# A change to a kernel

A Trainium2 kernel in raw Bass. Each change is traced through the code before it is run; then its result is given, and at the end why.

## The inputs

From the reference program:

~~~python
D_MODEL = 1024
BATCH = 1
SEQ = 512
DEPTH = 1
HEAD_DIM = 64
SWA_Q_HEADS = 8
SWA_KV_HEADS = 2
SWA_GROUP = SWA_Q_HEADS // SWA_KV_HEADS
WINDOW = 128
DIFF_HEADS = 4
DIFF_V_DIM = 2 * HEAD_DIM
SWA_WIDTH = SWA_Q_HEADS * HEAD_DIM
DIFF_WIDTH = DIFF_HEADS * DIFF_V_DIM
MIX_WIDTH = SWA_WIDTH + DIFF_WIDTH
QA_COLS = SWA_Q_HEADS * HEAD_DIM
KA_COLS = SWA_KV_HEADS * HEAD_DIM
VA_COLS = SWA_KV_HEADS * HEAD_DIM
QB_COLS = DIFF_HEADS * 2 * HEAD_DIM
KB_COLS = DIFF_HEADS * 2 * HEAD_DIM
VB_COLS = DIFF_HEADS * DIFF_V_DIM
IN_COLS = QA_COLS + KA_COLS + VA_COLS + QB_COLS + KB_COLS + VB_COLS
IN_SPLITS = (QA_COLS, QA_COLS + KA_COLS, QA_COLS + KA_COLS + VA_COLS,
             QA_COLS + KA_COLS + VA_COLS + QB_COLS,
             QA_COLS + KA_COLS + VA_COLS + QB_COLS + KB_COLS)
Q_BLOCK = 128
D_FF = 4 * D_MODEL
CONV_WIDTH = 3
EPS = 1e-6
N_HEADS = 16
ATTN_WIDTH = N_HEADS * HEAD_DIM
KV_LATENT = 128
IDX_HEADS = 8
IDX_DIM = 64
TOPK_MAX = 256
RNN_WIDTH = 1024
def setup_inputs(seed=0):
    out = dict(first_inputs(seed))
    for name, value in second_inputs(seed + 1).items():
        if name != "x":
            out[name + "_2"] = value
    return out
def setup_inputs(seed=0):
    import zlib
    import numpy as np
    out = dict(_drawn_inputs(seed))
    spreads = {}
    factors = {'diff_lq1': 8.0,
     'conv_b': 2.714,
     'norm_gain_2': 6.655,
     'b_merge_2': 37.799,
     'kv_norm_gain_2': 8.0,
     'idx_ln_gain_2': 8.0,
     'idx_ln_bias_2': 8.0,
     'conv_b_2': 24.26,
     'b_rg_a_2': 64.0,
     'b_rg_x_2': 64.0,
     'final_norm_gain_2': 31.111}
    for name, (base, spread) in spreads.items():
        noise = np.random.default_rng([zlib.crc32(name.encode()), seed]).standard_normal(out[name].shape)
        drawn = base * np.exp(spread * noise) if base else spread * noise
        out[name] = __import__('jax').numpy.asarray(drawn.astype(out[name].dtype))
    for name, factor in factors.items():
        out[name] = (out[name] * factor).astype(out[name].dtype)
    return out
~~~

## The kernel

This version passes the check below. Parts that the changes do not touch are left out, as marked.

~~~python
from contextlib import ExitStack
import concourse.bass as bass
from concourse import mybir
F32 = mybir.dt.float32
F32R = mybir.dt.float32r
I32 = mybir.dt.int32
ALU = mybir.AluOpType
ACT = mybir.ActivationFunctionType
AX_X = mybir.AxisListType.X
P = 128
S = 512
D = 1024
DC = D // P
NB = S // P
# ... lines 15 to 54 left out
def build(nc, panels, xT, cols_in, lamv_in, wi_in, rgw_in, uk_in, uv_in, outT):
    spill = nc.dram_tensor("x2_spill", (P, DC, S), F32, kind="Internal").ap()
    with ExitStack() as ctx:
# ... lines 58 to 68 left out
        XH = at("XH", [P, DC, S], 16, F32R)
        XL = at("XL", [P, DC, S], 32, F32R)
# ... lines 71 to 115 left out
        MD = at("MD", [P, 1152], 166)
# ... lines 117 to 141 left out
        PG = ctx.enter_context(nc.psum_tensor("PG", [P, 4, S], F32))
        PX = ctx.enter_context(nc.psum_tensor("PX", [P, 4, S], F32))
        BANKS = {"n2": [PX[:, 1, :], PX[:, 0, :], PX[:, 2, :], PG[:, 1, :], PX[:, 3, :], PG[:, 0, :]],
                 "n4": [PX[:, 0, :], PX[:, 1, :], PX[:, 2, :], PX[:, 3, :], PG[:, 0, :], PG[:, 1, :]]}
        for banks in BANKS.values():
            banks += banks[:2]
        TURN = {"n2": 0, "n4": 1}
# ... lines 149 to 178 left out
        SSB = small(NB)
        MSV = small(NB)
        MSR = small(NB)
        RTK = small(3 * NB)
# ... lines 183 to 197 left out
        dve_step = sem("dve_step")
        named = {}
        def once(name):
            if name not in named:
                named[name] = sem(name)
            return named[name]
# ... lines 204 to 223 left out
            sp.dma_start(RAW[:, 1, :], panels[1]).then_inc(raw_in[1], 16)
            sp.dma_start(LV[:], lamv_in).then_inc(loaded_lam, 16)
            with sp.Fori(1, NPANELS // 2) as i:
                for s in range(2):
                    sp.wait_ge(w_lo, i * 2 + (s - 1))
                    sp.dma_start(RAW[:, s, :], panels[bass.ds(i * 2 + s, 1), :, :].rearrange("a p n -> p (a n)"))\
                        .then_inc(raw_in[s], 16)
            for k in range(4):
                sp.wait_ge(once("out_ready"), 2 * k + 2)
                sp.dma_start(outT.rearrange("(c p) n -> p c n", p=P)[:, 2 * k:2 * k + 2, :], SQ2[:, 2 * k:2 * k + 2, :])\
                    .then_inc(stored, 16)
            sp.wait_ge(stored, 64)
        @block.gpsimd
        def _(pool):
            pool.memset(O1024[:], 1.0 / 1024).then_inc(consts, 1)
            pool.memset(IDN[:], 0.0).then_inc(consts, 1)
            pool.wait_ge(consts, 2)
            pool.affine_select(out=IDN[:], in_=IDN[:], compare_op=ALU.not_equal, fill=1.0, base=0,
                               pattern=[[-1, P]], channel_multiplier=1).then_inc(consts, 1)
            dist_i = PD[0][:, 0, :]
            pool.iota(EC[:].bitcast(I32), pattern=[[-1, S]], base=(NB - 1) * P, channel_multiplier=1).then_inc(consts, 1)
            pool.wait_ge(consts, 4)
            pool.tensor_copy(dist_i, EC[:].bitcast(I32)).then_inc(consts, 1)
            pool.wait_ge(consts, 5)
            pool.affine_select(out=EC[:], in_=dist_i, compare_op=ALU.is_ge, fill=FAR,
                               base=(NB - 1) * P, pattern=[[-1, S]], channel_multiplier=1).then_inc(consts, 1)
            pool.wait_ge(consts, 6)
            pool.affine_select(out=PD[1][:, 0, 0:256], in_=EC[:, 2 * P:], compare_op=ALU.is_ge, fill=FAR,
                               base=-1, pattern=[[1, 256]], channel_multiplier=-1).then_inc(consts, 1)
            pool.memset(O512[:], 1.0 / 512).then_inc(consts, 1)
            pool.memset(O128[:], 1.0 / 128).then_inc(consts, 1)
            for p in range(2, NPANELS):
                if LO_ON_DVE[p]:
                    continue
                s = p % 2
                pool.wait_ge(w_hi, p + 1)
                if LO_ON_DVE[p - 1]:
                    pool.wait_ge(w_lo, p)
                for q in range(4):
                    piece = slice(512 * q, 512 * q + 512)
                    ins = pool.tensor_tensor(WL[:, s].rearrange("p a b -> p (a b)")[:, piece], RAW[:, s, piece],
                                             WH[:, s].rearrange("p a b -> p (a b)")[:, piece].bitcast(F32), ALU.subtract)
# ... lines 266 to 272 stand in the diff
                order = [(m, c) for m in range(2) for c in range(DC)]
                if ready is not None:
                    order = [(m, c) for c in range(DC) for m in range(2)]
                for m, c in order:
                    if ready is not None and m == 0:
                        pe.wait_ge(ready[0], ready[1] + c + 1)
                    ms = slice(m * P, (m + 1) * P)
                    o = PG[:, 2 * s + m, :]
                    pe.matmul(o, WH[:, s, c, ms], xh[:, c, :], start=(c == 0), stop=False)
                    pe.matmul(o, WH[:, s, c, ms], xl[:, c, :], start=False, stop=False)
# ... lines 283 to 288 stand in the diff
                if piece == 0:
                    pe.wait_ge(w_lo, p + 1)
                    pe.wait_ge(evac, p - 1)
                passes = [(m, c, w, x) for m in range(2) for c in range(DC) for w, x in ((WH, XH), (WH, XL), (WL, XH))]
                for n in range(6 * piece, 6 * piece + 6):
                    m, c, w, x = passes[n]
                    mm = pe.matmul(PG[:, 2 * s + m, :], w[:, s, c, m * P:(m + 1) * P], x[:, c, :],
# ... lines 296 to 306 stand in the diff
            def mean_square(name, parts, bank=1, warm=0):
                for k, (signal, value, tile) in enumerate(parts):
                    if warm and k == 2:
                        keep_warm(8)
                    pe.wait_ge(signal, value)
                    mm = pe.matmul(PX[:, bank, :], O1024[:], tile, start=(k == 0), stop=(k == len(parts) - 1))
                mm.then_inc(once(name + "_sum"), 1)
            def keep_warm(n):
                for _ in range(n):
                    pe.matmul(PX[:, 3, 0:P], O1024[:], O1024[:], start=True, stop=True)
            def gemm_sums(name, norm, src, xh=XH, xl=XL, ready=None):
                gemm(name, xh, xl, ready)
                acc, sq = once(norm + "_acc"), once(norm + "_sq")
                mean_square(norm, [(acc, 1, src[:, 0, :]), (acc, 1, src[:, 1, :]), (sq, 4, src[:, 6, :]), (sq, 4, src[:, 7, :])],
                            warm=1)
                if name != "out2":
# ... lines 323 to 331 stand in the diff
                pe.wait_ge(w_lo, p + 1)
                if half == 0:
                    pe.wait_ge(evac, p - 2)
                for t in range(NB):
                    o = PG[:, (t + 2) % NB, :] if f else PX[:, t, :]
                    ts = slice(t * P, (t + 1) * P)
                    for c in range(4):
                        wh, wl = (w[:, p % 2].rearrange("p a b -> p (a b)")[:, c * S:(c + 1) * S] for w in (WH, WL))
                        ah, al = (a[:, q % 2, 4 * half + c, ts] for a in (AH, AL))
                        pe.matmul(o, ah, wh, start=(half == 0 and c == 0), stop=False)
                        pe.matmul(o, al, wh, start=False, stop=False)
                        mm = pe.matmul(o, ah, wl, start=False, stop=(half == 1 and c == 3))
                    if half == 1 and t < NB - 1:
                        mm.then_inc(once("dn_tile"), 1)
                mm.then_inc(panel_done, 1)
            def turn_back(norm, y, c, tiles):
                for t in tiles:
                    o = BANKS[norm][c][:, t * P:(t + 1) * P]
                    src = y[:, t, c * P:(c + 1) * P]
                    mm = pe.matmul(o, src, DG[:, t, :], start=True, stop=True)
                if NB - 1 in tiles:
                    mm.then_inc(once("tok_turned"), 1)
            def turn_all(norm, y, last_out):
                pe.wait_ge(once("tok_factor"), 4 * TURN[norm] + 2)
                for c in range(4):
                    turn_back(norm, y, c, (0, 1))
                pe.wait_ge(once("tok_factor"), 4 * TURN[norm] + 3)
                for c in range(4):
                    turn_back(norm, y, c, (2,))
                turn_back(norm, y, 4, (0, 1, 2))
                last_out()
                turn_back(norm, y, 5, (0, 1, 2))
                pe.wait_ge(once("tok_factor"), 4 * TURN[norm] + 4)
                for c in range(6):
                    turn_back(norm, y, c, (3,))
            def turn_rest(norm, y, new):
                def chunk_done(c):
                    pe.wait_ge(once(new), c + 1)
                    turn_back(norm, y, 6 + c, range(NB))
                return chunk_done
            pe.wait_ge(consts, 3)
            pe.wait_ge(raw_in[0], 16)
# ... lines 374 to 380 left out
            def fill_piece(n):
                k, piece = divmod(n, 8)
                m, quarter = divmod(piece, 4)
# ... lines 384 to 391 left out
                for c in (2 * quarter, 2 * quarter + 1):
                    for w, x in ((WH, XH), (WH, XL), (WL, XH)):
                        mm = pe.matmul(PX[:, 2, :], w[:, s, c, m * P:(m + 1) * P], x[:, c, :],
                                       start=(c == 0 and w is WH and x is XH), stop=(c == DC - 1 and w is WL))
# ... lines 396 to 401 left out
            def out_pass(o, p, t, c, c0, xh_first=False):
                s = p % 2
                wh, wl = (w[:, s].rearrange("p a b -> p (a b)")[:, (c - c0) * S:(c - c0 + 1) * S] for w in (WH, WL))
                xh, xl = (x[:, c, t * P:(t + 1) * P] for x in (XH, XL))
                pe.matmul(o, xh, wh, start=(c == c0), stop=False)
                pe.matmul(o, xl, wh, start=False, stop=False)
                return pe.matmul(o, xh, wl, start=False, stop=(c == c0 + 3))
# ... lines 409 to 548 left out
            turn_all("n2", Y4, lambda: pe.wait_ge(evac, FIRST["out1"][0] + 4))
            def unit_turn(pre, src, u, qb, maps):
# ... lines 551 to 553 left out
                for m in range(maps):
                    for kb in range(qb + 1):
                        mm = pe.transpose(PX[:, m, kb * P:(kb + 1) * P], src[u % 3][:, m, kb * P:(kb + 1) * P], IDN[:])
                mm.then_inc(once(pre + "_turned"), 1)
            gemm_norm("up0", "n3", SQY, "x2_split", chunk_done=turn_rest("n2", Y4, "x2_new"))
            gemm("up1")
            for q, nxt in enumerate(["up2", "up3", None, None]):
# ... lines 561 to 563 left out
                if nxt:
                    gemm(nxt)
            turn_all("n4", F4, lambda: pe.wait_ge(evac, FIRST["dn3"][0] + 4))
            def w_idx():
                pe.wait_ge(once("wi_split"), 2)
                for c in range(DC):
                    o = PX[0:8, 0, :]
                    pe.matmul(o, WIH[:, c, :], XH[:, c, :], start=(c == 0), stop=False)
                    pe.matmul(o, WIL[:, c, :], XH[:, c, :], start=False, stop=False)
                    mm = pe.matmul(o, WIH[:, c, :], XL[:, c, :], start=False, stop=(c == DC - 1))
# ... lines 574 to 588 left out
            gemm_norm("in2a", "n5", SQF, "x3_split", {1: w_idx, 2: kv_sums, 3: ln_sums, 4: turns},
                      turn_rest("n4", F4, "x3_new"))
# ... lines 591 to 603 left out
            gemm("xr")
            p0 = FIRST["rg"][0]
            pe.wait_ge(loaded_b2, 48)
            for t in range(4):
# ... lines 608 to 614 left out
                one_panel(p0 + 2 * t, p0 % 2)
                one_panel(p0 + 2 * t + 1, (p0 + 1) % 2)
            gemm("wr", RH, RL, ready=(once("rg_lo"), 0))
            def filler(u):
                k, piece = divmod(u, 8)
                m, quarter = divmod(piece, 4)
# ... lines 621 to 629 left out
                for c in (2 * quarter, 2 * quarter + 1):
                    for w, x in ((WH, XH), (WH, XL), (WL, XH)):
                        mm = pe.matmul(PX[:, 2, :], w[:, s, c, m * P:(m + 1) * P], x[:, c, :],
                                       start=(c == 0 and w is WH and x is XH), stop=(c == DC - 1 and w is WL))
# ... lines 634 to 672 left out
            one_panel(FIRST["ga"][0], FIRST["ga"][0] % 2)
# ... lines 674 to 698 left out
            for k in range(1, 4):
                one_panel(FIRST["mga"][0] + k, (FIRST["mga"][0] + k) % 2)
            gemm("ap", RH, OLO, ready=(once("o_split"), 0))
            gemm_sums("out2", "n6", GA, ready=(once("m_split"), 0))
        @block.scalar
        def _(act):
            step_ = Count(act_step)
# ... lines 706 to 721 left out
            def hi_squares(name, norm, dst, src):
                p0 = FIRST[name][0]
                for k in range(4):
# ... lines 725 to 728 left out
                    act.activation(dst[:, 2 * k:2 * k + 2, :], src[:, 2 * k:2 * k + 2, :], ACT.Square)\
                        .then_inc(once(norm + "_sq"), 1)
            def factor(name, dst, bank=1, count=1):
# ... lines 732 to 734 left out
                step_(act.activation(dst, PX[:, bank, :], ACT.Ln, bias=EPST))
                act.wait_ge(act_step, step_.n)
                act.activation(dst, dst, ACT.Exp, scale=-0.5).then_inc(once(name + "_r"), 1)
            def half_squares(norm, y, t, f, dump):
                act.activation(dump[:, 4 * f + t, :], y[:, t, f * S:(f + 1) * S], ACT.Square,
                               accum_out=(SSB if f else SSA)[:, t:t + 1]).then_inc(once("tok_sum"), 1)
            def token_factors(norm, y, last_out, dump, ahead):
                for t in range(NB):
                    if t < 3:
                        act.wait_ge(once("tok_y"), 3 * TURN[norm] + t + 1)
                    else:
                        act.wait_ge(*last_out)
                    half_squares(norm, y, t, 1, dump)
                    if t == 0:
                        act.wait_ge(once("tok_half"), TURN[norm] + 1)
                    act.wait_ge(once("tok_sum"), 8 * TURN[norm] + 5 + t)
                    act.activation(MSR[:, t:t + 1], SSB[:, t:t + 1], ACT.Sqrt, bias=MSV[:, t:t + 1], scale=1.0 / 1024)\
                        .then_inc(once("tok_root"), 1)
                hi_ahead(ahead)
            def squares(name, dst, src):
                for k in range(4):
                    act.activation(dst[:, 2 * k:2 * k + 2, :], src[:, 2 * k:2 * k + 2, :], ACT.Square)\
                        .then_inc(once(name + "_sq"), 1)
            def split(name, ready, src, cname=None, dst=XH, tiles=range(DC)):
                for c in tiles:
                    if ready is not None:
                        act.wait_ge(once(ready), c + 1)
                    if cname is None:
                        act.activation(dst[:, c, :], src[:, c, :], ACT.Copy).then_inc(once(name), 1)
                    else:
                        act.activation(dst[:, c, :], src[:, c, :], ACT.Copy, scale=col(cname, c)).then_inc(once(name), 1)
# ... lines 766 to 769 left out
            for k in range(4):
                act.wait_ge(loaded_x[k], 16)
                for c in (2 * k, 2 * k + 1):
                    act.activation(XH[:, c, :], XT[:, c, :], ACT.Copy, scale=col("attn_pre", c)).then_inc(once("x1_hi"), 1)
# ... lines 774 to 819 left out
            def mix_hi(k, tiles=None):
                for c in tiles or [3 + k]:
                    act.wait_ge(once("mix_y"), c + 1)
                    act.activation(XH[:, c, :], MIX[:, c, :], ACT.Copy).then_inc(once("mix_hi"), 1)
# ... lines 824 to 853 left out
            for t in range(NB):
                if t % 2 == 0:
                    act.wait_ge(*((once("y1_out"), 1) if t == 0 else (evac, FIRST["out1"][0] + 3)))
                half_squares("n2", Y4, t, 0, SQY)
            token_factors("n2", Y4, (evac, FIRST["out1"][0] + 4), SQY, FIRST["out1"][0] + 3)
# ... lines 859 to 904 left out
            for t in range(NB):
                if t % 2 == 0:
                    act.wait_ge(*((once("f_out"), 1) if t == 0 else (evac, p0 + 2)))
                half_squares("n4", F4, t, 0, SQF)
            hi_ahead(p0 + 2)
            token_factors("n4", F4, (evac, p0 + 4), SQF, p0 + 3)
# ... lines 911 to 962 left out
            for t in range(4):
# ... lines 964 to 970 left out
                for m in range(2):
                    step_(act.activation(r_[:, m, :], PX[:, m, :], ACT.Tanh, bias=HALF_B[:, 2 * t + m:2 * t + m + 1], scale=0.5))
# ... lines 973 to 978 left out
                act.wait_ge(act_step, step_.n)
# ... lines 980 to 1065 left out
        def _(dve):
            step_ = Count(dve_step)
            def link(ins):
                step_(ins)
                dve.wait_ge(dve_step, step_.n)
            def add_pairs(name, sq, last):
                for k in range(1, last + 1):
                    dve.wait_ge(once(name + "_sq"), k + 1)
                    ins = dve.tensor_tensor(sq[:, 0:2, :], sq[:, 0:2, :], sq[:, 2 * k:2 * k + 2, :], ALU.add)
                    if k < last:
                        link(ins)
                ins.then_inc(once(name + "_acc"), 1)
            def split(name, hi_name, src, cname=None, dh=XH, dl=XL, tiles=range(DC)):
                for c in tiles:
                    dve.wait_ge(once(hi_name), c + 1)
                    if cname is None:
                        ins = dve.tensor_tensor(dl[:, c, :], src[:, c, :], dh[:, c, :].bitcast(F32), ALU.subtract)
                    else:
                        ins = dve.scalar_tensor_tensor(out=dl[:, c, :], in0=src[:, c, :], scalar=col(cname, c),
# ... lines 1085 to 1093 left out
            def lo_ahead(p):
                if p + 2 < NPANELS and LO_ON_DVE[p + 2]:
                    if not LO_ON_DVE[p + 1]:
                        dve.wait_ge(w_lo, p + 2)
                    lo(p % 2, p + 3)
            def evac_sums(name, norm, sq, out):
                p0 = FIRST[name][0]
                for k in range(4):
                    dve.wait_ge(panel_done, p0 + k + 1)
                    out(k, psum_of(p0 + k), k % 2).then_inc(evac, 1)
                    lo_ahead(p0 + k)
                    if k == 2:
                        add_pairs(norm, sq, 2)
# ... lines 1107 to 1133 left out
            step_(dve.tensor_scalar(SUBLN, col("subln", 0), 1.0 - LAMBDA_INIT, None, ALU.mult))
            dve.wait_ge(loaded_lam, 16)
            for k in range(2):
                dve.tensor_tensor_reduce(out=R[:, k * HD:(k + 1) * HD], in0=LV[:, 2 * k, :], in1=LV[:, 2 * k + 1, :], scale=1.0,
                                         scalar=0.0, op0=ALU.mult, op1=ALU.add, accum_out=LDOT[:, k:k + 1])\
                    .then_inc(once("lam_dot"), 1)
            lru = col("lru", 0, 8)
            link(dve.tensor_scalar(SP[:, 0:8], lru, -1.0, None, ALU.mult))
            dve.tensor_tensor(SP[:, 0:8], SP[:, 0:8], lru, ALU.max).then_inc(once("lru_abs"), 1)
            step_(dve.tensor_scalar(NSK, col("sinks", 0, 8), -1.0, None, ALU.mult))
# ... lines 1144 to 1147 left out
            link(dve.tensor_scalar(LDOT[:, 0:1], LDOT[:, 0:1], LAMBDA_INIT, None, ALU.add))
            link(dve.tensor_tensor(LAM, LDOT[:, 0:1], LDOT[:, 1:2], ALU.subtract))
            dve.wait_ge(once("lru_exp"), 1)
            link(dve.tensor_scalar(SP[:, 0:8], SP[:, 8:16], 2.0, None, ALU.add))
            link(dve.reciprocal(SP[:, 0:8], SP[:, 0:8]))
            link(dve.tensor_tensor(SP[:, 0:8], SP[:, 0:8], SP[:, 8:16], ALU.mult))
            link(dve.tensor_tensor(SP[:, 8:16], SP[:, 0:8], SP[:, 0:8], ALU.mult))
            link(dve.tensor_scalar(SP[:, 16:24], SP[:, 8:16], 1.0 / 17, 1.0 / 15, ALU.mult, ALU.add))
            for d in (13, 11, 9, 7, 5, 3, 1):
                link(dve.tensor_tensor(SP[:, 16:24], SP[:, 16:24], SP[:, 8:16], ALU.mult))
                link(dve.tensor_scalar(SP[:, 16:24], SP[:, 16:24], 1.0 / d, None, ALU.add))
            link(dve.tensor_tensor(SP[:, 16:24], SP[:, 16:24], SP[:, 0:8], ALU.mult))
            link(dve.tensor_scalar(SP[:, 8:16], lru, -1.0, 0.0, ALU.mult, ALU.max))
            link(dve.scalar_tensor_tensor(out=SP[:, 0:8], in0=SP[:, 16:24], scalar=2.0, in1=SP[:, 8:16],
                                          op0=ALU.mult, op1=ALU.add))
            step_(dve.tensor_scalar(NEG_SP4, SP[:, 0:8], -4.0, None, ALU.mult))
            step_(dve.tensor_scalar(HALF_B, COL[:, COLS["b_rg_a"]:COLS["b_rg_a"] + 16], 0.5, None, ALU.mult))
            step_(dve.tensor_scalar(HALF_M, COL[:, COLS["b_merge"]:COLS["b_merge"] + 16], 0.5, None, ALU.mult))
            link(dve.tensor_scalar(POS_SP4, SP[:, 0:8], 4.0, None, ALU.mult))
            dve.wait_ge(once("n1_r"), 1)
            dve.wait_ge(once("q_scales"), 8)
            for k in range(3):
                dve.wait_ge(panel_done, k + 1)
                if k < 2:
                    for t in range(2):
                        ins = dve.scalar_tensor_tensor(out=PROJ[:, 2 * k + t, :], in0=PG[:, 2 * (k % 2) + t, :],
                                                       scalar=QSC[:, 2 * k + t:2 * k + t + 1], in1=R[:],
                                                       op0=ALU.mult, op1=ALU.mult)
                else:
                    ins = dve.tensor_tensor(two(PROJ, k), psum_of(k), rr(), ALU.mult)
                ins.then_inc(evac, 1)
            def att_logits(w):
# ... lines 1180 to 1187 left out
                for m in range(2):
# ... lines 1189 to 1192 left out
                    dve.tensor_tensor_reduce(out=PD[s][:, m, 0:n], in0=dist, in1=PG[:, 2 * (w % 2) + m, 0:n],
                                             scale=-slope, scalar=first, op0=ALU.add, op1=ALU.min,
                                             accum_out=NM3[:, 2 * s + m:2 * s + m + 1]).then_inc(once("att_logits"), 1)
            def att_probs(w):
# ... lines 1197 to 1199 left out
                link(dve.reciprocal(den, den))
# ... lines 1201 to 1204 left out
                else:
                    n = (qb + 1) * P
                    link(dve.tensor_scalar(RTL, den[:, 1:2], LAM, None, ALU.mult))
                    link(dve.tensor_scalar(PD[s][:, 1, 0:n], PD[s][:, 1, 0:n], RTL, None, ALU.mult))
                    ins = dve.scalar_tensor_tensor(out=PD[s][:, 0, 0:n], in0=PD[s][:, 0, 0:n], scalar=den[:, 0:1],
                                                   in1=PD[s][:, 1, 0:n], op0=ALU.mult, op1=ALU.subtract)
                ins.then_inc(once("att_probs"), 1)
            def fill1_out(k, m):
# ... lines 1213 to 1217 left out
                if 6 <= tile < 10:
                    ins = dve.scalar_tensor_tensor(out=PROJ[:, tile, :], in0=PX[:, 2, :], scalar=SCALE / SLOPES_1[2 + tile],
                                                   in1=R[:], op0=ALU.mult, op1=ALU.mult)
                else:
                    ins = dve.tensor_tensor(PROJ[:, tile, :], PX[:, 2, :], R[:], ALU.mult)
# ... lines 1223 to 1235 left out
                for c in tiles or [3 + k]:
                    dve.scalar_tensor_tensor(out=MIX[:, c, :], in0=MIX[:, c, :],
                                             scalar=col("swa_out", c) if k == 0 else SUBLN,
                                             in1=MR[:], op0=ALU.mult, op1=ALU.mult).then_inc(once("mix_y"), 1)
            def mix_lo(k, tiles=None):
                for c in tiles or [3 + k]:
                    dve.wait_ge(once("mix_hi"), c + 1)
                    dve.tensor_tensor(XL[:, c, :], MIX[:, c, :], XH[:, c, :].bitcast(F32), ALU.subtract)\
                        .then_inc(once("mix_split"), 1)
            def diff_out(h):
                dve.wait_ge(once("diff_pv"), h + 1)
                dve.tensor_copy(MIX[:, 4 + h, :], PX[:, 3, :]).then_inc(once("diff_out"), 1)
            dve.wait_ge(once("distances"), 2)
            att_logits(0)
            att_logits(1)
            att_probs(0)
            for w in range(32):
                if w % 2 == 1 and w <= 23:
                    fill1_out(w // 4, 0 if w % 4 == 1 else 1)
                if w >= 24:
                    low_out(w - 24)
                if w + 2 < 32:
                    att_logits(w + 2)
                if w + 1 < 32:
                    att_probs(w + 1)
                if w % NB == 1 and w >= 5:
                    swa_out(w // NB - 1) if w <= 17 else diff_out(w // NB - 5)
                if w in (20, 21):
                    mix_scale(0, (2 * w - 40, 2 * w - 39))
                if w >= 24 and w % NB == 0:
                    mix_scale((w - 20) // NB)
                if w == 22:
                    mix_lo(0, range(4))
                if w >= 25 and w % NB == 1:
                    mix_lo((w - 21) // NB)
            mix_scale(3)
            diff_out(3)
            mix_lo(3)
            mix_scale(4)
            mix_lo(4)
            def first_half(norm):
# ... lines 1277 to 1288 stand in the diff
            dve.wait_ge(panel_done, p + 1)
# ... lines 1290 to 1295 stand in the diff
                else:
# ... lines 1297 to 1306 stand in the diff
                        dve.wait_ge(once("tok_turned"), 8 * TURN[norm] + c + 1)
                        dve.scalar_tensor_tensor(out=XT[:, c, :], in0=BANKS[norm][c], scalar=col(cname, c),
                                                 in1=XT[:, c, :], op0=ALU.mult, op1=ALU.add).then_inc(once(new), 1)
                    if c >= 1:
                        k = c - 1
                        dve.wait_ge(once(hi_name), k + 1)
                        dve.scalar_tensor_tensor(out=XL[:, k, :], in0=XT[:, k, :], scalar=col(gain, k),
                                                 in1=XH[:, k, :].bitcast(F32), op0=ALU.mult, op1=ALU.subtract)\
                            .then_inc(once(lo_name), 1)
                lo_ahead(ahead)
            post("n2", "attn_post", "x2_new", "x2_hi", "x2_split", "ffn_pre", FIRST["out1"][0] + 3)
            add_pairs("n3", SQY, 3)
            dve.wait_ge(once("n3_r"), 1)
            def up(q):
                p0 = FIRST[f"up{q}"][0]
                def one(buf, c):
                    return buf[:, q % 2, c, :] if isinstance(c, int) else \
                        buf[:, q % 2, bass.ds(c, 1), :].rearrange("p a n -> p (a n)")
                def a_mult(n, b):
                    dve.wait_ge(once("tanh"), n)
                    link(dve.scalar_tensor_tensor(out=Z[:, b, :], in0=Z[:, b, :], scalar=1.0, in1=C[:, b, 0, :],
                                                  op0=ALU.add, op1=ALU.mult))
                    dve.scalar_tensor_tensor(out=Z[:, b, :], in0=Z[:, b, :], scalar=0.5, in1=C[:, b, 1, :],
                                             op0=ALU.mult, op1=ALU.mult).then_inc(once("a_ready"), 1)
                def a_lo(c, n, b):
                    dve.wait_ge(once("a_hi"), n)
                    dve.tensor_tensor(one(AL, c), Z[:, b, :], one(AH, c).bitcast(F32), ALU.subtract)\
                        .then_inc(once("a_lo"), 1)
                def panel(i, b, first):
                    p = i * 2 + (p0 + b)
                    c = i * 2 + b
                    n = c + 8 * q
                    dve.wait_ge(panel_done, p + 1)
                    dve.tensor_tensor(U[:, b], psum_of(p0 + b), rr(), ALU.mult).then_inc(evac, 1)
                    if not first:
                        a_mult(n, 1 - b)
                    lo((p0 + b) % 2, p + 3)
                    dve.wait_ge(evac, p + 1)
                    dve.wait_ge(once("conv0"), n + 1)
                    for m in range(2):
                        step_(dve.scalar_tensor_tensor(out=C[:, b, m, 1:], in0=U[:, b, m, 0:S - 1], scalar=col("cw1", n + 32 * m),
                                                       in1=C[:, b, m, 1:], op0=ALU.mult, op1=ALU.add))
                    dve.wait_ge(dve_step, step_.n)
                    for m in range(2):
                        step_(dve.scalar_tensor_tensor(out=C[:, b, m, 2:], in0=U[:, b, m, 0:S - 2], scalar=col("cw0", n + 32 * m),
                                                       in1=C[:, b, m, 2:], op0=ALU.mult, op1=ALU.add))
                    dve.wait_ge(dve_step, step_.n)
                    link(dve.scalar_tensor_tensor(out=Z[:, b, :], in0=C[:, b, 0, :], scalar=0.044715, in1=C[:, b, 0, :],
                                                  op0=ALU.mult, op1=ALU.mult))
                    dve.scalar_tensor_tensor(out=Z[:, b, :], in0=Z[:, b, :], scalar=1.0, in1=C[:, b, 0, :],
                                             op0=ALU.add, op1=ALU.mult).then_inc(once("inner"), 1)
                    if not first:
                        a_lo(c - 1, n, 1 - b)
                panel(0, 0, True)
                panel(0, 1, False)
                base, per = step_.n, 12
                with dve.Fori(1, 4) as i:
                    step_.n = i * per + (base - per)
                    panel(i, 0, False)
                    panel(i, 1, False)
                step_.n = base + 3 * per
                a_mult(8 * q + 8, 1)
                a_lo(7, 8 * q + 8, 1)
            up(0)
            up(1)
            def down_out(q):
                p0 = FIRST[f"dn{q}"][0]
                for k in range(4):
                    f, half = divmod(k, 2)
                    if half == 1:
                        for m in range(2):
                            if m == 0:
                                dve.wait_ge(once("dn_tile"), 6 * q + 3 * f + 2)
                            else:
                                dve.wait_ge(panel_done, p0 + k + 1)
                            src = PG[:, 2 - 2 * m:4 - 2 * m, :] if f else PX[:, 2 * m:2 * m + 2, :]
                            dst = F4[:, 2 * m:2 * m + 2, f * S:(f + 1) * S]
                            if q == 0:
                                ins = dve.tensor_scalar(dst, src, 1.0, None, ALU.mult)
                            else:
                                ins = dve.tensor_tensor(dst, src, dst, ALU.add)
                            ins.then_inc(evac, 1)
                    lo((p0 + k) % 2, p0 + k + 3)
            def down_last():
                p0 = FIRST["dn3"][0]
                for k in range(2):
                    if k == 1:
                        for m in range(2):
                            if m == 0:
                                dve.wait_ge(once("dn_tile"), 20)
                            else:
                                dve.wait_ge(panel_done, p0 + 2)
                            dst = F4[:, 2 * m:2 * m + 2, 0:S]
# ... lines 1400 to 1405 stand in the diff
                    else:
# ... lines 1407 to 1416 stand in the diff
            up(3)
            down_out(2)
            down_last()
            post("n4", "ffn_post", "x3_new", "x3_hi", "x3_split", "norm2", FIRST["dn3"][0] + 3)
            add_pairs("n5", SQF, 3)
            dve.wait_ge(once("n5_r"), 1)
            p0 = FIRST["in2a"][0]
            for t in range(7):
                if t == 1:
                    dve.wait_ge(once("wi_hi"), 1)
                    dve.tensor_tensor(WIL[:], WIR[:], WIH[:].bitcast(F32), ALU.subtract).then_inc(once("wi_split"), 2)
                dve.wait_ge(panel_done, p0 + t + 1)
                dst = CKV[:] if t == 0 else two(QI, t - 1) if t < 3 else two(QT, t - 3)
                dve.tensor_tensor(dst, psum_of(p0 + t), rr(), ALU.mult).then_inc(evac, 1)
                if t == 2:
                    dve.wait_ge(once("wx_ready"), 1)
                    dve.scalar_tensor_tensor(out=WXT[0:8, :], in0=PX[0:8, 0, :], scalar=IDX_HEADS ** -0.5 * HD ** -0.5,
                                             in1=R[0:8, :], op0=ALU.mult, op1=ALU.mult).then_inc(once("wxt"), 1)
                    dve.wait_ge(once("ln_mean"), 1)
                    dve.wait_ge(evac, p0 + 1)
                    dve.scalar_tensor_tensor(out=KC[:], in0=PX[:, 3, :], scalar=-1.0, in1=CKV[:, 1, :],
                                             op0=ALU.mult, op1=ALU.add).then_inc(once("ln_x"), 1)
                    dve.wait_ge(once("kv_r"), 1)
                    dve.scalar_tensor_tensor(out=CKV[:, 0, :], in0=CKV[:, 0, :], scalar=col("kv_norm", 0), in1=CSQ[:, 0, :],
                                             op0=ALU.mult, op1=ALU.mult).then_inc(once("kv_done"), 1)
                if t == 4:
                    dve.wait_ge(once("ln_r"), 1)
                    dve.wait_ge(once("ln_x"), 1)
                    link(dve.scalar_tensor_tensor(out=KC[:], in0=KC[:], scalar=col("ln_g", 0), in1=CSQ[:, 1, :],
                                                  op0=ALU.mult, op1=ALU.mult))
                    dve.tensor_scalar(CKV[:, 1, :], KC[:], col("ln_b", 0), None, ALU.add).then_inc(once("ki_done"), 1)
                    dve.wait_ge(once("qi_hi"), 1)
                    dve.wait_ge(evac, p0 + 3)
                    dve.tensor_tensor(QIL[:], QI[:], QIH[:].bitcast(F32), ALU.subtract).then_inc(once("idx_split"), 1)
                if t == 6:
                    dve.wait_ge(once("ki_hi"), 1)
                    dve.wait_ge(once("ki_done"), 1)
                    dve.tensor_tensor(KIL[:], CKV[:, 1, :], KIH[:].bitcast(F32), ALU.subtract).then_inc(once("idx_split"), 1)
                if t == 5:
                    dve.wait_ge(once("wx_turned"), 1)
                    link(dve.tensor_scalar(WX, PX[:, 3, 0:32], 1.0, None, ALU.mult))
            OFF = {1: 0, 2: 256, 3: 640}
            for u in range(24):
                qb, j = u // 8 + 1, u % 8
                n = (qb + 1) * P
                acc = MD[:, OFF[qb]:OFF[qb] + n]
                if j == 0:
                    link(dve.tensor_scalar(acc, EC[:, (3 - qb) * P:], 1e29, -3e38, ALU.is_ge, ALU.mult))
                dve.wait_ge(once("idx_relu"), u + 1)
                dve.scalar_tensor_tensor(out=acc, in0=RLU[:, u % 2, 0:n], scalar=WX[:, 8 * qb + j:8 * qb + j + 1],
                                         in1=acc, op0=ALU.mult, op1=ALU.add).then_inc(once("idx_acc"), 1)
                dve.wait_ge(once("idx_acc"), u + 1)
            def settled():
                dve.wait_ge(dve_step, step_.n)
                dve.memset(WORD, 0.0)
            def topk_round():
                blocks = [(M8[:, 8 * qb - 8:8 * qb], MD[:, OFF[qb]:OFF[qb] + (qb + 1) * P]) for qb in (1, 2, 3)]
                for m8, w in blocks:
                    step_(dve.max(m8, w))
                settled()
                for m8, w in blocks:
                    step_(dve.match_replace(out=w, in_to_replace=m8, in_values=w, imm_value=-3.3e38))
                settled()
            def rg_conv(t):
                xc = XC[:, t % 2]
                dve.wait_ge(once("rg_conv0"), 2 * t + 2)
                for d in (1, 2, 3):
                    for m in range(2):
                        ins = dve.scalar_tensor_tensor(out=xc[:, m, d:], in0=XR[:, 2 * t + m, 0:S - d],
                                                       scalar=col("rw", (3 - d) * 8 + 2 * t + m), in1=xc[:, m, d:],
                                                       op0=ALU.mult, op1=ALU.add)
                        step_(ins) if d < 3 else ins.then_inc(once("rg_conv"), 1)
                    if d < 3:
                        dve.wait_ge(dve_step, step_.n)
            p0 = FIRST["xr"][0]
            for t in range(4):
                dve.wait_ge(panel_done, p0 + t + 1)
                dve.tensor_tensor(two(XR, t), psum_of(p0 + t), rr(), ALU.mult).then_inc(evac, 1)
                lo_ahead(p0 + t)
# ... lines 1496 to 1509 left out
            def mr_out(t):
                dve.wait_ge(panel_done, p0 + 2 * t + 2)
                dve.tensor_tensor(two(GA, t), psum_of(p0 + 1), rr(), ALU.mult).then_inc(evac, 1)
                lo_ahead(p0 + 2 * t + 1)
            for t in range(4):
# ... lines 1515 to 1525 left out
                dve.scalar_tensor_tensor(out=i_, in0=i_, scalar=1.0, in1=xc, op0=ALU.add, op1=ALU.mult)\
                    .then_inc(once("rg_ix"), 1)
                dve.wait_ge(once("rg_a"), t + 1)
                link(dve.tensor_tensor(m_, a_, a_, ALU.mult))
                dve.wait_ge(once("rg_tanh"), t + 1)
                dve.scalar_tensor_tensor(out=m_, in0=m_, scalar=1.0, in1=r_, op0=ALU.add, op1=ALU.mult)\
# ... lines 1532 to 1535 left out
                link(dve.scalar_tensor_tensor(out=i_, in0=i_, scalar=0.5, in1=m_, op0=ALU.mult, op1=ALU.mult))
                dve.wait_ge(panel_done, p0 + 2 * t + 1)
                dve.tensor_tensor(two(GR, t), psum_of(p0), rr(), ALU.mult).then_inc(evac, 1)
                for m in range(2):
                    step_(dve.tensor_tensor_scan(out=XR[:, 2 * t + m, :], data0=a_[:, m, :], data1=i_[:, m, :],
                                                 initial=0.0, op0=ALU.mult, op1=ALU.add))
                dve.wait_ge(evac, p0 + 2 * t + 1)
                dve.wait_ge(once("rg_tg"), t + 1)
                link(dve.scalar_tensor_tensor(out=GR[:, tt, :], in0=r_, scalar=1.0, in1=GR[:, tt, :],
                                              op0=ALU.add, op1=ALU.mult))
                lo_ahead(p0 + 2 * t)
# ... lines 1547 to 1551 left out
            for t in range(4):
                dve.wait_ge(panel_done, p0 + t + 1)
                dve.wait_ge(once("mr_sg"), t + 1)
                dve.scalar_tensor_tensor(out=two(M2, t), in0=two(GA, t), scalar=1.0, in1=psum_of(p0 + t),
                                         op0=ALU.add, op1=ALU.mult).then_inc(evac, 1)
            dve.tensor_scalar(NEC[:], EC[:, 3 * P:], -1.0, None, ALU.mult).then_inc(once("md_done"), 1)
            link(dve.tensor_scalar(MD[:], MD[:], -3.2e38, -FAR, ALU.is_ge, ALU.mult))
# ... lines 1559 to 1574 left out
            def silu_ga(k):
                dve.wait_ge(once("sig_ga"), k + 1)
                dve.wait_ge(evac, FIRST["ga"][0] + k + 1)
                dve.scalar_tensor_tensor(out=two(GA, k), in0=SGA[:], scalar=1.0, in1=two(GA, k),
                                         op0=ALU.add, op1=ALU.mult).then_inc(once("silu_ga"), 1)
            def mla_logits(u):
# ... lines 1581 to 1587 left out
                for m in range(2):
                    dve.tensor_tensor_reduce(out=PM[s][:, m, 0:n], in0=dist, in1=PG[:, 2 * (u % 2) + m, 0:n],
                                             scale=1.0, scalar=-3e38, op0=ALU.add, op1=ALU.max,
# ... lines 1591 to 1594 left out
            def mla_probs(u, qb):
# ... lines 1596 to 1598 left out
                link(dve.reciprocal(den, den))
# ... lines 1600 to 1635 left out
            for t in range(4):
# ... lines 1637 to 1640 left out
                dve.scalar_tensor_tensor(out=SG[:], in0=MGA[t][:], scalar=1.0, in1=psum_of(p0 + t),
                                         op0=ALU.add, op1=ALU.mult).then_inc(evac, 1)
                dve.wait_ge(evac, p0 + t + 1)
                dve.tensor_tensor(two(M2, t), two(M2, t), SG[:], ALU.add).then_inc(once("m_ready"), 2)
# ... lines 1645 to 1650 left out
            evac_sums("out2", "n6", GA, lambda k, ps, b: dve.scalar_tensor_tensor(
                out=two(M2, k), in0=ps, scalar=0.5, in1=two(XT, k), op0=ALU.mult, op1=ALU.add))
# ... lines 1653 to 1720 left out
~~~

## The check

Each version is built for the chip and then run in the instruction-level simulator with its race detector on. The run must end, and the outputs must be finite and agree with the reference within bounds. A version can fail by a data race, a semaphore race, a deadlock, NaN or inf, wrong values, a read of memory that it has not written, or a refusal by the build. The simulator fills memory that was never written with NaN and refuses most reads of bytes that still belong to an earlier tile.

## Change 1, to the kernel above

~~~diff
--- before.py
+++ after.py
@@ -266,7 +266,7 @@
                 ins.then_inc(w_lo, 1)
         @block.tensor
         def _(pe):
-            def one_panel(p, s, xh=XH, xl=XL, ready=None, chunk_done=None):
+            def one_panel(p, s, xh=XH, xl=XL, ready=None, chunk_done=None, quarter_done=None):
                 pe.wait_ge(w_lo, p + 1)
                 if not (isinstance(p, int) and p < 2):
                     pe.wait_ge(evac, p - 1)
@@ -283,6 +283,8 @@
                     mm = pe.matmul(o, WL[:, s, c, ms], xh[:, c, :], start=False, stop=(c == DC - 1))
                     if chunk_done is not None and m == 1 and c < 2:
                         chunk_done(c)
+                    if quarter_done is not None and (m, c) == (0, 3):
+                        quarter_done()
                 mm.then_inc(panel_done, 1)
             def panel_piece(p, piece):
                 s = p % 2
@@ -296,11 +298,12 @@
                                    start=(n % 24 == 0), stop=(n % 24 == 23))
                 if piece == 7:
                     mm.then_inc(panel_done, 1)
-            def gemm(name, xh=XH, xl=XL, ready=None, after={}, chunk_done=None):
+            def gemm(name, xh=XH, xl=XL, ready=None, after={}, chunk_done=None, quarter={}):
                 p0, _ = FIRST[name]
-                peeled = 1 + max([-1, *after, 0 if ready else -1, 1 if p0 == 0 else -1])
+                peeled = 1 + max([-1, *after, *quarter, 0 if ready else -1, 1 if p0 == 0 else -1])
                 for k in range(peeled):
-                    one_panel(p0 + k, (p0 + k) % 2, xh, xl, ready if k == 0 else None, chunk_done if k == 0 else None)
+                    one_panel(p0 + k, (p0 + k) % 2, xh, xl, ready if k == 0 else None, chunk_done if k == 0 else None,
+                              quarter.get(k))
                     if k in after:
                         after[k]()
                 pairs(pe, name, lambda p, k, b, i: one_panel(p, (p0 + peeled + b) % 2, xh, xl), peeled)
@@ -323,9 +326,11 @@
                     keep_warm(30)
             def gemm_norm(name, norm, src, ready, more={}, chunk_done=None):
                 acc = once(norm + "_acc")
-                gemm(name, ready=(once(ready), 0),
-                     after={0: lambda: mean_square(norm, [(acc, 1, src[:, 0, :]), (acc, 1, src[:, 1, :])]), **more},
-                     chunk_done=chunk_done)
+                sums = {0: lambda: mean_square(norm, [(acc, 1, src[:, 0, :]), (acc, 1, src[:, 1, :])])}
+                if chunk_done is None:
+                    gemm(name, ready=(once(ready), 0), after={**sums, **more})
+                else:
+                    gemm(name, ready=(once(ready), 0), after=more, chunk_done=chunk_done, quarter={1: sums[0]})
             def down_panel(q, k):
                 p = FIRST[f"dn{q}"][0] + k
                 f, half = divmod(k, 2)
@@ -1277,12 +1282,15 @@
                 dve.wait_ge(once("tok_sum"), 8 * TURN[norm] + NB)
                 dve.tensor_scalar(MSV, SSA, 1.0 / 1024, EPS, ALU.mult, ALU.add).then_inc(once("tok_half"), 1)
             def token_factor(norm, t):
-                v, r = MSV[:, t:t + 1], [RTK[:, 3 * t + k:3 * t + k + 1] for k in range(3)]
+                r = [RTK[:, 3 * t + k:3 * t + k + 1] for k in range(3)]
+                if t == 0:
+                    dve.wait_ge(once("tok_half"), TURN[norm] + 1)
+                dve.wait_ge(once("tok_sum"), 8 * TURN[norm] + NB + t + 1)
+                step_(dve.scalar_tensor_tensor(out=r[2], in0=SSB[:, t:t + 1], scalar=1.0 / 1024, in1=MSV[:, t:t + 1],
+                                               op0=ALU.mult, op1=ALU.add))
                 dve.wait_ge(once("tok_root"), 4 * TURN[norm] + t + 1)
                 link(dve.reciprocal(r[0], MSR[:, t:t + 1]))
-                link(dve.scalar_tensor_tensor(out=v, in0=SSB[:, t:t + 1], scalar=1.0 / 1024, in1=v,
-                                              op0=ALU.mult, op1=ALU.add))
-                link(dve.scalar_tensor_tensor(out=r[1], in0=r[0], scalar=v, in1=r[0], op0=ALU.mult, op1=ALU.mult))
+                link(dve.scalar_tensor_tensor(out=r[1], in0=r[0], scalar=r[2], in1=r[0], op0=ALU.mult, op1=ALU.mult))
                 link(dve.tensor_scalar(r[1], r[1], -0.5, 1.5, ALU.mult, ALU.add))
                 dve.tensor_scalar(DG[:, t, :], IDN[:], r[0], r[1], ALU.mult, ALU.mult).then_inc(once("tok_factor"), 1)
             p = FIRST["out1"][0] + 2
@@ -1290,6 +1298,7 @@
             for k in range(2):
                 dve.tensor_tensor(Y4[:, 2 * k:2 * k + 2, 0:S], PG[:, 2 * k:2 * k + 2, :], two(Y1, k), ALU.add)\
                     .then_inc(evac if k else once("y1_out"), 1)
+            lo_ahead(p)
             for t in range(NB):
                 if t < 3:
                     dve.wait_ge(once("y1_tile"), t + 1)
@@ -1297,10 +1306,12 @@
                     dve.wait_ge(panel_done, p + 2)
                 dve.tensor_tensor(Y4[:, t, S:], PX[:, (0, 2, 3)[t], :] if t < 3 else PG[:, 0, :], PROJ[:, 14 + t, :], ALU.add)\
                     .then_inc(once("tok_y") if t < 3 else evac, 1)
-                if t == 0:
+                if t == 1:
                     first_half("n2")
-                    lo_ahead(p)
-                token_factor("n2", t)
+                if t in (1, 2):
+                    token_factor("n2", t - 1)
+            token_factor("n2", 2)
+            token_factor("n2", 3)
             def post(norm, cname, new, hi_name, lo_name, gain, ahead):
                 for c in range(DC + 1):
                     if c < DC:
@@ -1400,6 +1411,7 @@
                             dve.tensor_tensor(dst, PX[:, 2 * m:2 * m + 2, :], dst, ALU.add)\
                                 .then_inc(evac if m else once("f_out"), 1 + m)
                     lo((p0 + k) % 2, p0 + k + 3)
+                lo_ahead(p0 + 2)
                 for t in range(NB):
                     if t < 3:
                         dve.wait_ge(once("dn_tile"), 22 + t)
@@ -1407,10 +1419,12 @@
                         dve.wait_ge(panel_done, p0 + 4)
                     dst = F4[:, t, S:]
                     dve.tensor_tensor(dst, PG[:, (t + 2) % NB, :], dst, ALU.add).then_inc(once("tok_y") if t < 3 else evac, 1 + t // 3)
-                    if t == 0:
+                    if t == 1:
                         first_half("n4")
-                        lo_ahead(p0 + 2)
-                    token_factor("n4", t)
+                    if t in (1, 2):
+                        token_factor("n4", t - 1)
+                token_factor("n4", 2)
+                token_factor("n4", 3)
             down_out(0)
             up(2)
             down_out(1)
~~~

### Trace

1. The diff in order.
 - `one_panel` gains `quarter_done`, called after the matmuls of (m, c) = (0, 3).
 - `gemm` gains `quarter`, which enters `peeled` and goes to `one_panel` by index.
 - `gemm_norm` moves the `mean_square` (PX bank 1, `_acc`, `_sum`) from after panel 0 into panel 1 when `chunk_done` is given (up0 and in2a).
 - `token_factor` puts the mean square in r[2], a column of `RTK`, instead of `MSV`. It computes this before the `tok_root` wait, with waits on `tok_half` and `tok_sum`.
 - n2 tile loop: `lo_ahead(p)` moves ahead of the tiles, `first_half` moves to t = 1, and the factors run one tile late with two after the loop.
 - `down_last`: the same for n4.

2. Does the new callback fire once, and in a legal spot? up0 calls `gemm` with `quarter={1: sums[0]}`. Old `peeled` was 1; now it is 1 + max(-1, 1, 0) = 2. Panel 0 gets `quarter.get(0)` = None. Panel 1 has ready None, so its order is m = 0, c = 0..7, and then m = 1. Pair (0, 3) occurs once, after 12 matmuls. The remaining panels are 8 - 2 = 6, an even count. `pairs` is left out, but its function uses `p0 + peeled + b`, so parity follows. For in2a, `more` has keys 1 to 4, so `peeled` stays 5. Panel 1 carries both the quarter and `w_idx`, and `w_idx` comes afterwards, on PX bank 0.

3. Does the sum in the middle of panel 1 disturb an open accumulation? Panel 1 holds PG[2s]; the sum starts in PX[1]. The Trainium skill's PSUM page says a first matmul clears the bits only of its own 2 KiB bank, so the PG group is safe.

4. Is PX[1] free by then? In n2 it holds chunks 0 and 6, in n4 chunks 1 and 7, all read by `post`. The sum waits on `_acc`, which `add_pairs("n3", SQY, 3)` raises after `post` on the DVE queue. Also, panel 0 waits for `x2_split` up to 8, and split k follows `x2_hi` k, so all eight XT updates are complete. Panel 0's waits close it.

5. Panel 1 now starts before `_acc` is seen. Could it write a PG bank that `post` still reads (chunks 3 and 5 in PG[1] and PG[0], n4 chunks 4 and 5)? PE passes panel 0 only with all eight splits, and those follow every chunk read. No unread chunk remains.

6. Can the later sum form a cycle? Chain: DVE waits `n3_r`; ACT needs `n3_sum`; PE needs panel 1's entry, `w_lo >= p0+2` and `evac >= p0`. `evac` p0 comes from out1's last tile. For `w_lo`, `post` ends with `lo_ahead(FIRST["out1"][0] + 3)`, which concerns panel out1+5 = up0+1. That precedes `add_pairs` and the `n3_r` wait. Its high part comes from `hi_ahead(ahead)` at the end of `token_factors`. If GpSimd makes the low part, it waits only on `w_hi`, and on `w_lo` if the panel before it is on DVE. Panel 1 needs no evacuation of panel 0. The n5 chain has the same shape with dn3+5 = in2a+1. No cycle.

7. `token_factor` values. r[2] = SSB/1024 + MSV, where MSV = SSA/1024 + EPS: the value that `v` used to receive. MSV is no longer overwritten, and the ACT root uses the same bias. `RTK` has 3*NB = 12 columns; the highest index is 3*3+2 = 11. Each operand is a [P,1] SBUF column with an immediate 1/1024, and r[2] is then a pointer scalar, which the VectorE page allows.

8. Are those reads ordered? The VectorE page warns that queue order does not make a same-engine read-after-write safe. MSV is written by `first_half` with an increment on `tok_half`, and t = 0 waits for `TURN+1`; later t follow that wait. SSB[t] carries `tok_sum` number 8T+5+t on ACT; the new wait is 8T+4+t+1, which is equal. r[2] is written under `step_` alone, but the following `link(dve.reciprocal(...))` waits for a `dve_step` count that includes it before r[1] reads r[2]. Ordered.

9. Run the n2 handshake. DVE: tile 0 (`tok_y` 1), tile 1 (`tok_y` 2), `first_half` (needs `tok_sum` 4), factor 0 (needs `tok_sum` 5, `tok_root` 1). ACT at t = 0 needs `tok_y` 1, then `tok_half` 1: available. DVE tile 2 (`tok_y` 3), factor 1 (root 2): ACT needed `tok_y` 2. DVE tile 3 (`evac`), factor 2 (root 3, `tok_y` 3), factor 3 (root 4, ACT needs `evac` out1+4). Every producer precedes its consumer. n4 differs only in offsets of 3, 4 and 8.

10. Do the turned chunks overwrite unread tiles? In n2, tiles 0, 1 and 2 are in PX0, PX2 and PX3, tile 3 in PG0. `turn_all` writes PX1, PX0, PX2, PG1 at factor 2; factor 1 is now after tile 2. PX3 is written after factor 3, PG0 after `evac` out1+4. In n4, tiles sit in PG2, PG3, PG0, PG1; PG0 is written after factor 3 and PG1 after `evac` dn3+4. All are later than the reads. Tile 3's `panel_done` belongs to a panel that precedes `turn_all`; n2's PE lines there are left out, but the later factor is first awaited inside `turn_all`.

11. Suspicion: the early `lo_ahead(p0 + 2)` in `down_last` no longer follows `dn_tile` 22, so does it overwrite WL while panel dn3+2 reads it? The body of `lo` is left out. The subtraction needs the new WH, so it must follow `w_hi`; `down_out` already calls `lo` at k = 0 with no `panel_done` wait before it, and the GpSimd copy waits on `w_hi`, with no `panel_done` wait either. The new WH of in2a+0 replaces the WH that panel dn3+2 reads, so that high write must itself follow the panel. The printed lines therefore support an order through `w_hi`. In n2 `panel_done >= p+1` is waited directly.

12. Does the early `lo_ahead` block? In n4 ACT does its first-half squares, enabled by DVE's `f_out` and `evac`, then `hi_ahead(p0 + 2)`, before any `tok_y` wait. Panel dn3+2 needs `w_lo` dn3+3, which the DVE produced at k = 0. So DVE's wait ends. In n2 no `hi_ahead(out1+2)` stands from the half-squares loop to `token_factors`; the old DVE order already issued this low part before `tok_y` 2, which ACT awaits before its final `hi_ahead`. So that high part, if DVE needs it, lies before the half-squares loop, clear of `tok_y` 1 as well.

13. Weighing: no fault was found. The riskiest new access is the WL write by the early `lo_ahead(p0 + 2)`, held by the `w_hi` chain, whose body is partly unseen; next is r[2], closed by `link(dve.reciprocal(r[0], MSR[:, t:t + 1]))`. The forecast is a pass.

Verdict before the run: it passes the check (chance of passing: 89 in 100).

### Result

The version passed the check. It also gave the right result on a Trainium2 chip.

## Why change 1 passed

A near version failed with a data race:

~~~text
RaceCondition: Single-core race (core 0)
READ(SM_129) without proper synchronization with prior op WRITE(SM_129) which is DVE instruction #403, but this READ is only synchronized with DVE instructions through #401.
Prior Instruction I-7703 : DVE TensorScalarPtr wait:S[tok_sum]>=4 out=[dt.float32@SM_129_set+201:[[240, 128], [1, 4]]] in=[dt.float32@SM_129_set+193:[[240, 128], [1, 4]], 0.0009765625, 0.000001] op0=AluOpType.mult reverse0=False op1=AluOpType.add reverse1=False apply_transpose=False is_tensor_scalar_addr=False is_scalar_tensor_tensor=False is_tensor_tensor_scan=False negate_second_output=False  update:S[tok_half]++1
[cut]
~~~

From that version to this one:

~~~diff
--- before.py
+++ after.py
@@ -1284,4 +1284,6 @@
             def token_factor(norm, t):
                 r = [RTK[:, 3 * t + k:3 * t + k + 1] for k in range(3)]
+                if t == 0:
+                    dve.wait_ge(once("tok_half"), TURN[norm] + 1)
                 dve.wait_ge(once("tok_sum"), 8 * TURN[norm] + NB + t + 1)
                 step_(dve.scalar_tensor_tensor(out=r[2], in0=SSB[:, t:t + 1], scalar=1.0 / 1024, in1=MSV[:, t:t + 1],
~~~

The place where the near version breaks is the early mean square in `token_factor`. It reads `MSV`, which `first_half` writes on the same engine with `.then_inc(once("tok_half"), 1)`. The old order read `MSV` only after the `tok_root` wait, and ACT raises `tok_root` only after its own `tok_half` wait, so the write was covered. Moved ahead of `tok_root`, the read needs its own wait: `dve.wait_ge(once("tok_half"), TURN[norm] + 1)`. It stands at t == 0, and the later factors follow it on the DVE queue.

The near version differs only in lacking that wait. Its message names I-7703, waiting on `tok_sum` >= 4 and updating `tok_half`: `first_half` of n2. A later read is ordered only through DVE #401, while the write is #403. The reader is cut from the message; it is likely the `in1=MSV[:, t:t + 1]` operand. The remaining `tok_sum` wait orders ACT's write of `SSB`, not DVE's write of `MSV`.

The rule is in the Trainium skill's VectorE page and agrees with the message: queue order alone does not make a same-engine read-after-write safe. Putting the sum in r[2] also leaves `MSV` intact for ACT's bias, so the early write needs no `tok_root` wait.

The trace in hindsight. The forecast was right. Step 8 decided it: it paired the `MSV` write with the `tok_half` wait and r[2] with the `link` after it. Step 9 is false in "n4 differs only in offsets of 3, 4 and 8": `tok_half` is offset by `TURN[norm]`, which is 1 for n4. The handshake it runs is otherwise right.

Steps 11 and 12 rest on left-out lines: the body of `lo`, the ACT code around `w_hi`, and where the high part for out1+4 is made. The passing run settles in the simulator their doubts about an early WL write and a blocked `lo_ahead`. Step 13 ranked that WL write as the riskiest access and r[2] next, and did not name `MSV`; the near version's run shows `MSV` to be a real hazard.

To carry over. When a DVE read is moved ahead of a cross-engine wait, check whether that wait also covered an earlier DVE write of the same bytes, and whether a wait on that write's own semaphore replaces it.
